# A change to a kernel

A Trainium2 kernel in Tile. Each change is traced through the code before it is run; then its result is given, and at the end why.

## The inputs

From the reference program:

~~~python
D_MODEL = 1024
BATCH = 1
SEQ = 1024
DEPTH = 1
D_MIX = D_MODEL
ATTN_HEADS = 8
ATTN_KV_HEADS = 2
ATTN_HEAD_DIM = 64
ATTN_GROUP = ATTN_HEADS // ATTN_KV_HEADS
WINDOW = 128
BLOCK = 128
N_BUCKETS = 32
MAX_DISTANCE = 128
GDN_HEADS = 4
GDN_HEAD_DIM = 128
CONV_K = 5
CHUNK = 64
N_DIR = 2
D_FF = 4 * D_MODEL
EPS = 1e-6
ATTN_Q = ATTN_HEADS * ATTN_HEAD_DIM
ATTN_KV = ATTN_KV_HEADS * ATTN_HEAD_DIM
GDN_W = GDN_HEADS * GDN_HEAD_DIM
D_IN = ATTN_Q + 2 * ATTN_KV + 4 * GDN_W + 2 * N_DIR * GDN_HEADS
SPLIT_POINTS = (ATTN_Q,
                ATTN_Q + ATTN_KV,
                ATTN_Q + 2 * ATTN_KV,
                ATTN_Q + 2 * ATTN_KV + 3 * GDN_W,
                ATTN_Q + 2 * ATTN_KV + 4 * GDN_W,
                ATTN_Q + 2 * ATTN_KV + 4 * GDN_W + N_DIR * GDN_HEADS)
kernel_name = "hymba_swa_gdn_relu2_encoder"
_drawn_inputs = setup_inputs
def setup_inputs(seed: int = 0) -> dict:
    key = jax.random.key(seed)
    ks = jax.random.split(key, 16)
    nrm = lambda k, shape, scale: jax.random.normal(k, shape, dtype=jnp.float32) * scale
    gain = lambda k, shape: 1.0 + 0.02 * jax.random.normal(k, shape, dtype=jnp.float32)
    dt = jnp.exp(jax.random.uniform(ks[7], (DEPTH, N_DIR, GDN_HEADS), minval=math.log(1e-3), maxval=math.log(1e-1)))
    return {
        "x": nrm(ks[0], (BATCH, SEQ, D_MODEL), 1.0),
        "norm_mix_w": gain(ks[1], (DEPTH, D_MODEL)),
        "w_in": nrm(ks[2], (DEPTH, D_MODEL, D_IN), D_MODEL ** -0.5),
        "rel_bias": nrm(ks[3], (N_BUCKETS, ATTN_HEADS), 0.5),
        "attn_sink": nrm(ks[4], (DEPTH, ATTN_HEADS), 1.0),
        "conv_w": nrm(ks[5], (DEPTH, CONV_K, 3 * GDN_W), CONV_K ** -0.5),
        "gdn_a_log": jnp.log(jax.random.uniform(ks[6], (DEPTH, N_DIR, GDN_HEADS), minval=1.0, maxval=16.0)),
        "gdn_dt_bias": dt + jnp.log(-jnp.expm1(-dt)),
        "gdn_norm_w": gain(ks[8], (DEPTH, GDN_HEAD_DIM)),
        "w_out": nrm(ks[9], (DEPTH, D_MIX, D_MODEL), D_MIX ** -0.5),
        "norm_ffn_w": gain(ks[10], (DEPTH, D_MODEL)),
        "w_ffn_in": nrm(ks[11], (DEPTH, D_MODEL, D_FF), D_MODEL ** -0.5),
        "w_ffn_out": nrm(ks[12], (DEPTH, D_FF, D_MODEL), D_FF ** -0.5),
        "norm_final_w": gain(ks[13], (D_MODEL,)),
    }
def setup_inputs(seed=0):
    import zlib
    import numpy as np
    out = dict(_drawn_inputs(seed))
    spreads = {}
    factors = {'norm_mix_w': 3.943,
     'attn_sink': 64.0,
     'gdn_norm_w': 6.504,
     'norm_ffn_w': 11.493,
     'norm_final_w': 20.031,
     'rel_bias': 3.047}
    for name, (base, spread) in spreads.items():
        noise = np.random.default_rng([zlib.crc32(name.encode()), seed]).standard_normal(out[name].shape)
        drawn = base * np.exp(spread * noise) if base else spread * noise
        out[name] = __import__('jax').numpy.asarray(drawn.astype(out[name].dtype))
    for name, factor in factors.items():
        out[name] = (out[name] * factor).astype(out[name].dtype)
    return out
~~~

## The kernel

This version passes the check below. Parts that the changes do not touch are left out, as marked.

~~~python
import contextlib
import itertools
import numpy as np
import concourse.bass as bass
import concourse.tile as tile
from concourse import mybir
from concourse.masks import make_identity
F32 = mybir.dt.float32
F32R = mybir.dt.float32r
BF16 = mybir.dt.bfloat16
AF = mybir.ActivationFunctionType
ALU = mybir.AluOpType
AX = mybir.AxisListType
P = 128
SEQ = 1024
D = 1024
NT = SEQ // P
NK = D // P
HALF = 512
GH = 4
DFF = 4096
EPS = 1e-6
WINDOW = 128
NBUCKETS = 32
MAXDIST = 128
NEG = -1e30
C_AQ, C_AK, C_AV = 0, 512, 640
C_GQ, C_GK, C_GV, C_Z, C_AB = 768, 1280, 1792, 2304, 2816
SECOND = ("P1", "P2", "P6", "P5", "P7", "P3", "P4")
SECOND_RIGHT = {"P1": "B11", "P2": "B21", "P6": "T2", "P5": "T1", "P7": "T3", "P3": "B22", "P4": "N4"}
def bucket_onehot():
# ... lines 32 to 43 left out
    return out
def weave(*streams):
    live = [[0.0, i, g, w] for i, (g, w) in enumerate(streams)]
    while live:
        s = min(live, key=lambda e: (e[0], e[1]))
        try:
            v = next(s[2])
            s[0] += v / s[3]
            yield v
        except StopIteration:
            live.remove(s)
def run(gen):
    for _ in gen:
        pass
def chain(*gens):
    for g in gens:
        yield from g
class Block:
    def __init__(self, tc, io):
        self.tc, self.nc, self.io = tc, tc.nc, io
        self.n = 0
    def name(self, tag):
        self.n += 1
        return f"{tag}_{self.n}"
    def buf(self, tag, bufs, shape, dt=F32):
        return self.pool.tile(list(shape), dt, name=self.name(tag), tag=tag, bufs=bufs)
    def pg(self, shape=(P, SEQ), dt=F32):
        return self.buf("pg", 24, shape, dt)
    def dbl(self, shape=(P, 2, SEQ), dt=F32):
        return self.buf("dbl", 2, shape, dt)
    def sc(self, shape=(P, SEQ), dt=F32):
        return self.buf("sc", 4, shape, dt)
    def wr(self, shape=(P, 4, 256), dt=F32):
        return self.buf("wr", 4, shape, dt)
    def wh(self, shape=(P, SEQ), dt=F32R):
        return self.buf("wh", 3, shape, dt)
    def wl(self, shape=(P, SEQ), dt=F32R):
        return self.buf("wl", 3, shape, dt)
    def pt(self, shape=(P, HALF), dt=F32):
        return self.buf("pt", 12, shape, dt)
    def small(self, shape, bufs=12, tag="sm", dt=F32):
        return self.few.tile(list(shape), dt, name=self.name(tag), tag=tag, bufs=bufs)
    def ps(self, tag, shape=(P, HALF)):
        return self.psum.tile(list(shape), F32, name=self.name(tag), tag=tag, bufs=4)
    def split(self, raw, h, l, eng=None):
        nc = self.nc
        a = nc.scalar.copy(out=h, in_=raw)
        b = (eng or nc.gpsimd).tensor_tensor(out=l, in0=raw, in1=h.bitcast(F32), op=ALU.subtract)
        return [a.ins, b.ins]
    def behind(self, instructions):
        stack = contextlib.ExitStack()
        for i in instructions:
            stack.enter_context(self.tc.issue_after(i))
        return stack
    def mm3(self, ps, wh, wl, xh, xl, first, last, onto=False):
        nc = self.nc
        nc.tensor.matmul(ps, wh, xh, start=first, stop=False, skip_group_check=onto)
        nc.tensor.matmul(ps, wh, xl, start=False, stop=False, skip_group_check=onto)
        return nc.tensor.matmul(ps, wl, xh, start=False, stop=last, skip_group_check=onto)
    def setup(self):
        nc, io, c = self.nc, self.io, self.const
        t = lambda name, shape, dt=F32: c.tile(list(shape), dt, name=name)
# ... lines 106 to 119 left out
        ps = self.ps("psB", (P, 77))
# ... lines 121 to 124 left out
        self.w_mix, self.w_ffn, self.w_gdn = cols[:, 60:68], cols[:, 68:76], cols[:, 76:77]
    def setup2(self):
        nc, io, c = self.nc, self.io, self.const
        t = lambda name, shape, dt=F32: c.tile(list(shape), dt, name=name)
# ... lines 129 to 155 left out
        self.ssk, self.irk, self.rk2 = (self.head.tile([P, GH, NT], F32, name=n) for n in ("ssk", "irk", "rk2"))
        self.ssq = t("ssq", (P, GH, NT))
    def rstd(self, ss, out):
        nc = self.nc
        nc.gpsimd.tensor_scalar(out=ss, in0=ss, scalar1=1.0 / D, scalar2=EPS, op0=ALU.mult, op1=ALU.add)
        nc.gpsimd.tensor_tensor(out=out, in0=ss, in1=self.nhalf_exp[:, :1], op=ALU.pow)
    def load_x(self, t):
        x = self.pg((P, D))
        self.nc.sync.dma_start(out=x, in_=self.io["x"][0, t * P:(t + 1) * P, :])
        return x
    def norm_rows(self, x, dst=None):
        nc = self.nc
        ss, rs = self.small((P, 1)), self.small((P, 1))
        xs = dst if dst is not None else x
        scr = self.pt((P, D), BF16)
        nc.scalar.activation(out=scr, in_=x, func=AF.Square, accum_out=ss)
        self.rstd(ss, rs)
        nc.vector.tensor_scalar(out=xs, in0=x, scalar1=rs, scalar2=None, op0=ALU.mult)
        return xs
    def transpose_row(self, row, i, ps, k):
        self.nc.tensor.transpose(ps[:, i * P:(i + 1) * P], row[:, k * P:(k + 1) * P], self.ident)
    def split_rows(self, ps, w, k, out):
        nc = self.nc
        t = self.pg((P, 2, HALF), F32R)
        nc.scalar.activation(out=t[:, 0], in_=ps, func=AF.Copy, scale=w[:, k:k + 1])
        nc.vector.scalar_tensor_tensor(out=t[:, 1], in0=ps, scalar=w[:, k:k + 1], in1=t[:, 0].bitcast(F32),
                                       op0=ALU.mult, op1=ALU.subtract)
        out.append(t)
    def transpose_split(self, rows, w, pstag, out):
        for k in range(NK):
            ps = self.ps(pstag)
            for i in range(4):
                self.transpose_row(rows[i], i, ps, k)
            self.split_rows(ps, w, k, out)
            yield 0.5
    def transpose_first(self, rows, w, out):
        ps = [self.ps("psA" if k < 4 else "psB") for k in range(NK)]
        for i in range(4):
            for k in range(NK):
                self.transpose_row(rows[i], i, ps[k], k)
        for k in range(NK):
            self.split_rows(ps[k], w, k, out)
    def load_w(self, srcs):
        raws = []
        for kh in range(2):
            raw = self.wr()
            for sl, ap in srcs(kh):
                self.nc.sync.dma_start(out=raw[:, :, sl], in_=ap)
            raws.append(raw)
        return raws
    def w_cols(self, w, c0, n):
        return lambda kh: [(slice(0, n), w[kh * 512:(kh + 1) * 512, c0:c0 + n].rearrange("(k p) c -> p k c", p=P))]
    def split_w(self, raws, view):
        h, l = self.wh((P, NK, P)), self.wl((P, NK, P))
        for kh in range(2):
            self.split(view(raws[kh]), h[:, 4 * kh:4 * kh + 4, :], l[:, 4 * kh:4 * kh + 4, :])
        return h, l
    def gemm(self, ws, xs, pstag):
        ps = self.ps(pstag)
        for k in range(NK):
            self.mm3(ps, ws[0][:, k, :], ws[1][:, k, :], xs[k][:, 0], xs[k][:, 1], k == 0, k == NK - 1)
        return ps
    def pair(self, raws, order=None):
        ws = []
        for half in range(2):
            for i in range(2):
                if half == 0:
                    ws.append(self.split_w(raws, lambda r: r[:, :, i * P:(i + 1) * P]))
                yield i, half, self.gemm(ws[i], self.xt[half], "psA")
    def load_ab(self):
        raw = self.wr((P, NK, 16))
        self.nc.sync.dma_start(out=raw, in_=self.io["w_in"][0, :, C_AB:C_AB + 16].rearrange("(k p) c -> p k c", p=P))
        return raw
    def proj_ab(self, raw):
        nc = self.nc
        wt = self.wh((P, 2, NK, 32))
        whl, whz = wt[:, 0], wt[:, 1]
        nc.scalar.copy(out=whl[:, :, 0:16], in_=raw)
        nc.gpsimd.tensor_tensor(out=whl[:, :, 16:32], in0=raw, in1=whl[:, :, 0:16].bitcast(F32), op=ALU.subtract)
        nc.vector.tensor_copy(out=whz[:, :, 0:16], in_=whl[:, :, 0:16].bitcast(F32))
        zero = self.small((P, NK * 16), bufs=1, tag="zab")
        nc.gpsimd.memset(zero, 0.0)
        nc.vector.tensor_copy(out=whz[:, :, 16:32], in_=zero.rearrange("p (k c) -> p k c", k=NK))
        ab = self.sc((32, SEQ))
        for half in range(2):
            ps = self.ps("psA")
            for k in range(NK):
                x = self.xt[half][k]
                nc.tensor.matmul(ps[:32, :], whl[:, k, :], x[:, 0], start=k == 0, stop=False)
                nc.tensor.matmul(ps[:32, :], whz[:, k, :], x[:, 1], start=False, stop=k == NK - 1)
            nc.vector.tensor_copy(out=ab[:, half * HALF:(half + 1) * HALF], in_=ps[:32, :])
            yield
        ps = self.ps("psB", (P, NT, 32))
# ... lines 249 to 254 left out
    def gates(self, ps):
        nc = self.nc
        c = self.const
        mk = lambda name: c.tile([P, NT, 8], F32, name=name)
        tmp = lambda: self.small((P, NT, 8), bufs=6, tag="gt")
        vt = nc.vector
        bc = lambda a: a.unsqueeze(1).to_broadcast([P, NT, 8])
        u, nb = tmp(), tmp()
        vt.tensor_tensor(out=u, in0=ps[:, :, 0:8], in1=bc(self.dtb), op=ALU.add)
# ... lines 264 to 296 left out
        nc.scalar.activation(out=self.egl, in_=gps[:, 1], func=AF.Exp)
        vt.tensor_tensor(out=self.ew, in0=gps[:, 1], in1=gc2, op=ALU.subtract)
        nc.scalar.activation(out=self.ew, in_=self.ew, func=AF.Exp)
        tp = self.ps("psB", (64, P))
        nc.tensor.transpose(tp, gc2.rearrange("p c x -> p (c x)"), self.ident)
        rr = self.sc((64, 2, P))
        part = self.small((64, 3, P), bufs=1, tag="gparts", dt=BF16)
        nc.scalar.copy(out=part[:, 0, :], in_=tp)
        vt.tensor_copy(out=rr[:, 0, :], in_=part[:, 0, :])
        vt.tensor_tensor(out=rr[:, 1, :], in0=tp, in1=rr[:, 0, :], op=ALU.subtract)
        vt.tensor_copy(out=part[:, 1, :], in_=rr[:, 1, :])
        vt.tensor_copy(out=rr[:, 0, :], in_=part[:, 1, :])
        vt.tensor_tensor(out=part[:, 2, :], in0=rr[:, 1, :], in1=rr[:, 0, :], op=ALU.subtract)
        self.grow = c.tile([P, GH, P], BF16, name="grow")
        nc.gpsimd.memset(self.grow, 0.0)
        for r in range(3):
            nc.sync.dma_start(out=self.gcd[r], in_=part[:, r, :])
        nc.sync.dma_start(out=self.grow[0:48], in_=self.gcd.rearrange("r (a h) t -> (r a) h t", h=GH))
        self.cc, self.w2 = mk("cc"), mk("w2")
    def conv_silu(self, ct, raw, out):
        nc = self.nc
        acc = self.sc((P, SEQ)) if out is None else out
        w = self.conv[:, ct, :]
        nc.vector.tensor_scalar(out=acc, in0=raw[:, 2:2 + SEQ], scalar1=w[:, 2:3], scalar2=None, op0=ALU.mult)
        for j in (0, 1, 3, 4):
            nc.vector.scalar_tensor_tensor(out=acc, in0=raw[:, j:j + SEQ], scalar=w[:, j:j + 1], in1=acc,
                                           op0=ALU.mult, op1=ALU.add)
        nc.scalar.activation(out=acc, in_=acc, func=AF.Silu)
        return acc
    def proj_conv(self, c0, kind, raws=None):
        nc = self.nc
        for p in range(2):
            if raws is None:
                raws = self.load_w(self.w_cols(self.io["w_in"][0], c0 + 256 * p, 256))
            bufs = []
            for i, half, ps in self.pair(raws):
                if half == 0:
                    raw = self.sc((P, SEQ + P))
                    nc.gpsimd.memset(raw[:, 0:2], 0.0)
                    nc.gpsimd.memset(raw[:, SEQ + 2:SEQ + 4], 0.0)
                    bufs.append(raw)
                raw = bufs[i]
                nc.scalar.copy(out=raw[:, 2 + half * HALF:2 + (half + 1) * HALF], in_=ps)
                yield 5.2
                if half == 1:
                    h = 2 * p + i
                    ct = {"q": 0, "k": 4, "v": 8}[kind] + h
                    if kind == "k":
                        if i == 0:
                            both = self.dbl()
                        out = both[:, i]
                    else:
                        out = None if kind == "v" else self.pg()
                    out = self.conv_silu(ct, raw, out)
                    getattr(self, "head_" + kind)(h, out)
            raws = None
    def transposed(self, src, half, tag="psB"):
        nc = self.nc
        ps = self.ps(tag, (P, 4, P))
        for i in range(4):
            o = half * HALF + i * P
            nc.tensor.transpose(ps[:, i, :], src[:, o:o + P], self.ident)
        return ps
    def sumsq(self, ps, dst):
        scr = self.small((P, P), bufs=2, tag="scr")
        for i in range(4):
            self.nc.scalar.activation(out=scr, in_=ps[:, i, :], func=AF.Square, accum_out=dst[:, i:i + 1])
# ... lines 364 to 367 left out
        for half in range(2):
# ... lines 369 to 381 left out
    def head_q(self, h, out):
        self.qT[h] = out
        self.nc.sync.dma_start(out=self.qtd[h], in_=out)
        for half in range(2):
            ps = self.transposed(out, half)
            self.sumsq(ps, self.ssq[:, h, 4 * half:4 * half + 4])
    def head_v(self, h, out):
        nc = self.nc
        for half in range(2):
            ps = self.transposed(out, half)
            v = self.pt((P, 4, P))
            sl = slice(4 * half, 4 * half + 4)
            nc.vector.tensor_tensor(out=v, in0=ps, in1=self.irk[:, h, sl].unsqueeze(2).to_broadcast([P, 4, P]), op=ALU.mult)
            nc.sync.dma_start(out=self.kvd[sl, :, 1, h, :].rearrange("c t d -> t c d"), in_=v)
    def proj_z(self):
        nc = self.nc
        for p in range(2):
            raws = self.load_w(self.w_cols(self.io["w_in"][0], C_Z + 256 * p, 256))
            for i, half, ps in self.pair(raws):
                z = self.pt()
                nc.scalar.activation(out=z, in_=ps, func=AF.Silu)
                nc.sync.dma_start(out=self.zd[2 * p + i, :, half * HALF:(half + 1) * HALF], in_=z)
                yield 5.2
    def proj_attn(self):
        nc = self.nc
        w = self.io["w_in"][0]
        raws = self.load_w(self.w_cols(w, C_AK, 256))
        lo, up = slice(0, 64), slice(64, 128)
        self.kh, self.kl = [self.pg(dt=F32R) for _ in range(2)], [self.pg(dt=F32R) for _ in range(2)]
        for v, o in enumerate((up, lo)):
            nc.vector.tensor_copy(out=self.kl[v][o, :], in_=self.zero[o, :].to_broadcast([64, SEQ]))
        self.va = self.pg((P, NT, P))
        for i, half, ps in self.pair(raws):
            tok = slice(half * HALF, (half + 1) * HALF)
            t = self.pt()
            nc.vector.tensor_copy(out=t, in_=ps)
            if i == 0:
                swap = self.pt()
                nc.sync.dma_start(out=swap[up, :], in_=t[lo, :])
                nc.sync.dma_start(out=swap[lo, :], in_=t[up, :])
                for v, (r, o) in enumerate(((lo, up), (up, lo))):
                    nc.scalar.copy(out=self.kh[v][r, tok], in_=t[r, :])
                    nc.scalar.copy(out=self.kh[v][o, tok], in_=swap[o, :])
                    nc.gpsimd.tensor_tensor(out=self.kl[v][r, tok], in0=t[r, :], in1=self.kh[v][r, tok].bitcast(F32),
                                            op=ALU.subtract)
            else:
                pv = self.transposed(t, 0)
                nc.vector.tensor_copy(out=self.va[:, 4 * half:4 * half + 4, :], in_=pv)
            yield 5.2
        for kv in range(2):
            raws = self.load_w(self.w_cols(w, C_AQ + 256 * kv, 256))
            for i, half, ps in self.pair(raws):
                q, qh = self.pt(), self.pt(dt=F32R)
                nc.vector.tensor_scalar(out=q, in0=ps, scalar1=0.125, scalar2=None, op0=ALU.mult)
                nc.scalar.copy(out=qh, in_=q)
                nc.gpsimd.tensor_tensor(out=q, in0=q, in1=qh.bitcast(F32), op=ALU.subtract)
                for part, t in enumerate((qh.bitcast(F32), q)):
                    nc.sync.dma_start(out=self.qad[kv, part, i, :, half * HALF:(half + 1) * HALF], in_=t)
                if i == 1 and half == 0:
                    self.qs.append(self.query(0, kv))
                yield 5.2
    def bias_rows(self):
        nc = self.nc
        rb = self.small((NBUCKETS + 1, 8), bufs=1, tag="rb")
        nc.gpsimd.memset(rb[NBUCKETS:NBUCKETS + 1, :], 1.0)
        nc.sync.dma_start(out=rb[0:NBUCKETS, :], in_=self.io["rel_bias"])
        oh = self.pt((NBUCKETS + 1, 512))
        nc.sync.dma_start(out=oh, in_=self.io["onehot"])
        ps = self.ps("psB")
        nc.tensor.matmul(ps[:8, :], rb, oh, start=True, stop=True)
        row = self.pt((8, 512))
        nc.vector.tensor_copy(out=row, in_=ps[:8, :])
        nc.sync.dma_start(out=self.biasd, in_=row.unsqueeze(1).to_broadcast([8, 32, 512]))
    def bias_table(self):
        self.bias = []
        for b in range(4):
            t = self.pg((P, 2, 3 * P))
            for m in range(4):
                src = bass.AP(tensor=self.biasd.tensor,
                              offset=self.biasd.offset + 2 * b * 32 * 512 + P - 1 - 32 * m,
                              ap=[[511, 32], [32 * 512, 2], [1, 3 * P]])
                self.nc.scalar.dma_start(out=t[32 * m:32 * m + 32], in_=src)
            self.bias.append(t)
    def attn_scores(self, n, kv, mx, q, mk):
        nc = self.nc
        lo, hi = max(n - 1, 0), min(n + 2, NT)
        width, boff = (hi - lo) * P, (lo - (n - 1)) * P
        tiles = []
        for gp in range(2):
            s = mk((P, 2, 3 * P))
            for i in range(2):
                g = 2 * gp + i
                head = 4 * kv + g
                ps = self.ps("psA")
                keys = slice(lo * P, hi * P)
                nc.tensor.matmul(ps[:, :width], q[:, g, :], self.kh[kv][:, keys], start=True, stop=False)
                nc.tensor.matmul(ps[:, :width], q[:, g, :], self.kl[kv][:, keys], start=False, stop=True)
                nc.vector.tensor_tensor_reduce(out=s[:, i, :width], in0=ps[:, :width],
                                               in1=self.bias[head // 2][:, head % 2, boff:boff + width],
                                               op0=ALU.add, op1=ALU.max, scale=1.0, scalar=-3e38,
                                               accum_out=mx[:, g:g + 1])
            tiles.append(s)
        nm, es, sm = (self.small((P, 4), tag="nm", bufs=12) for _ in range(3))
        ns = self.nsink[:, 4 * kv:4 * kv + 4]
        nc.vector.scalar_tensor_tensor(out=nm, in0=mx, scalar=-1.0, in1=ns, op0=ALU.mult, op1=ALU.min)
        nc.vector.tensor_tensor(out=es, in0=nm, in1=ns, op=ALU.subtract)
        nc.scalar.activation(out=es, in_=es, func=AF.Exp)
        for g in range(4):
# ... lines 490 to 498 left out
    def attn_transpose(self, tiles, kbs):
        nc = self.nc
        out = []
        for j in range(len(kbs)):
            ps = self.ps("psA", (P, 4, P))
            for g in range(4):
                nc.tensor.transpose(ps[:, g, :], tiles[g // 2][:, g % 2, j * P:(j + 1) * P], self.ident)
            pt = self.pt((P, 4, P))
            nc.scalar.copy(out=pt, in_=ps)
            out.append(pt)
        return out
    def attn_value(self, n, pts, kbs):
        nc = self.nc
        ps = self.ps("psA")
        last = len(kbs) - 1
        for j in range(last, -1, -1):
            for kv in (1, 0):
                nc.tensor.matmul(ps[64 * kv:64 * kv + 64, :], self.va[:, kbs[j], 64 * kv:64 * kv + 64],
                                 pts[kv][j].rearrange("p g q -> p (g q)"), start=j == last, stop=j == 0)
        o = self.pt()
        nc.vector.tensor_copy(out=o, in_=ps)
        nc.sync.dma_start(out=self.mad[n], in_=o)
    def query(self, n, kv):
        q = self.pt((P, 4, P), F32R)
        for part in range(2):
            o = 64 * (kv ^ part)
            src = self.qad[kv, part, :, :, n * P:(n + 1) * P].rearrange("i (g c) t -> c (i g) t", c=64)
            self.nc.sync.dma_start(out=q[o:o + 64].bitcast(F32), in_=src)
        return q
    def attention(self):
        steps = [(n, kv) for n in range(NT) for kv in range(2)]
        qs = self.qs
        open_, pts = [], []
        def close():
            n, kv, tiles, kbs = open_.pop(0)
            pts.append(self.attn_transpose(tiles, kbs))
            yield 1.3
            if kv == 1:
                self.attn_value(n, pts[:], kbs)
                pts.clear()
                yield 2.6
        for i, (n, kv) in enumerate(steps):
            mk = self.pg if i % 3 == 2 else self.wr
            open_.append((n, kv, *self.attn_scores(n, kv, self.small((P, 4), tag="nm", bufs=12), qs.pop(0), mk)))
            if i + 2 < len(steps):
                qs.append(self.query(*steps[i + 2]))
            yield 1.3
            if len(open_) > 2:
# ... lines 547 to 549 left out
    def prep(self):
        nc = self.nc
        self.diag = [self.pg((P, 32, 32)) for _ in range(2)]
        for c in range(NT):
            sl = slice(c * P, (c + 1) * P)
            gg, kq = self.ps("psB", (P, GH, P)), self.ps("psB", (P, GH, P))
            for h in range(GH):
                nc.tensor.matmul(gg[:, h, :], self.kT[h][:, sl], self.kT[h][:, sl], start=True, stop=True)
            for h in range(GH):
                nc.tensor.matmul(kq[:, h, :], self.kT[h][:, sl], self.qT[h][:, sl], start=True, stop=True)
            for d in range(2):
                dec, at = self.pt((P, GH, P)), self.pt((P, GH, P))
                rows = self.ps("psB", (P, GH, P))
                i = 2 * c + d
                nc.tensor.matmul(rows, self.selb[:, i:i + 1].to_broadcast([P, P]), self.grow, start=True, stop=False)
                nc.tensor.matmul(rows, self.identb, self.maskb[d].unsqueeze(1).to_broadcast([P, GH, P]),
                                 start=False, stop=True)
                for h in range(GH):
                    i = 4 * d + h
                    nc.scalar.activation(out=dec[:, h, :], in_=rows[:, h, :], func=AF.Exp,
                                         bias=self.ngc[:, c, i:i + 1])
                for h in range(GH):
                    i = 4 * d + h
                    nc.vector.scalar_tensor_tensor(out=at[:, h, :], in0=dec[:, h, :],
                                                   scalar=self.cc[:, c, i:i + 1], in1=gg[:, h, :],
                                                   op0=ALU.mult, op1=ALU.mult)
                for q in range(4):
                    r = slice(32 * q, 32 * q + 32)
                    nc.scalar.copy(out=self.diag[d][r, :, 4 * c:4 * c + 4].rearrange("p i h -> p h i"),
                                   in_=at[r, :, r])
                nc.sync.dma_start(out=self.atd[c, :, d], in_=at)
                nc.vector.tensor_tensor(out=dec, in0=dec, in1=kq, op=ALU.mult)
                nc.sync.dma_start(out=self.pd[c, :, d], in_=dec)
                yield 1.5
    def eliminate(self):
        nc = self.nc
        m, t = self.dbl((P, 2, 32, 32)), self.dbl((P, 2, 32, 32))
        for d in range(2):
            nc.vector.transpose(out=m[:, d].rearrange("p a b -> p b a") if d else m[:, d], in_=self.diag[d])
        nc.gpsimd.memset(t.rearrange("p d a b -> p (d a b)"), 0.0)
        nc.gpsimd.memset(t.rearrange("p d a b -> p d (a b)")[:, :, 0:1024:33], 1.0)
        elim = self.pt((P, 2 * 256))
        yield 1.1
        for k in range(31):
            rr, xx = slice(k + 1, 32), slice(0, k + 1)
            nr, nx = 31 - k, k + 1
            tmp = elim[:, :2 * nr * nx].rearrange("p (d a b) -> p d a b", d=2, a=nr)
            nc.vector.tensor_tensor(out=tmp, in0=m[:, :, rr, k:k + 1].to_broadcast([P, 2, nr, nx]),
                                    in1=t[:, :, k:k + 1, xx].to_broadcast([P, 2, nr, nx]), op=ALU.mult)
            nc.vector.tensor_tensor(out=t[:, :, rr, xx], in0=t[:, :, rr, xx], in1=tmp, op=ALU.subtract)
            yield 0.8
        self.tdiag = t
    def diag_blocks(self):
        nc = self.nc
        for d in range(2):
            a, b = self.sc((P, 32, 32)), self.sc((P, 32, 32))
            nc.vector.transpose(out=b, in_=self.tdiag[:, d])
            nc.vector.transpose(out=a, in_=self.tdiag[:, d].rearrange("p i x -> p x i"))
            self.ct[d], self.ctt[d] = (b, a) if d else (a, b)
            yield 2.4
    def invert(self, tt, steps):
        nc = self.nc
        blk = lambda q: slice(32 * q, 32 * q + 32)
        ct, ctt = self.ct, self.ctt
        pairs = (((0, 1), (2, 3)), ((1, 0), (3, 2)))
        sub = ((0, 1), (3, 2))
        lo, hi = slice(0, 64), slice(64, 128)
        ends = ((lo, hi), (hi, lo))
        flat = lambda a: a.rearrange("p c h x -> p (c h) x")
        for i in steps:
            ns = slice(8 * i, 8 * i + 8)
            at = []
            both = self.dbl((P, 2, 2, GH, P))
            for d in range(2):
                a = both[:, d]
                nc.sync.dma_start(out=a, in_=self.atd[2 * i:2 * i + 2, :, d].rearrange("c p h x -> p c h x"))
                at.append(flat(a))
                mk = {(0, 1): self.wh, (0, 2): self.wl}.get((d, i))
                tt[d][i] = mk((P, 2, GH, P), F32) if mk else self.pg((P, 2, GH, P))
                nc.gpsimd.memset(tt[d][i].rearrange("p c h x -> p (c h x)"), 0.0)
            t = [flat(tt[d][i]) for d in range(2)]
            def diagonal(d):
                for q in range(4):
                    out, src = t[d][blk(q), :, blk(q)], ctt[d][blk(q), :, ns].rearrange("p x n -> p n x")
                    nc.vector.tensor_copy(out=out, in_=src) if d else nc.scalar.copy(out=out, in_=src)
            px = self.ps("psB", (P, 8, 32))
            for n in range(8):
# ... lines 637 to 641 left out
            x32 = self.pt((P, 8, 32))
            moved = nc.scalar.copy(out=x32, in_=px)
            yield 1.4
            diagonal(1)
# ... lines 646 to 657 left out
            for d in range(2):
# ... lines 659 to 662 left out
                for q in (a, b):
                    c = slice(32 * (q % 2), 32 * (q % 2) + 32)
                    nc.scalar.copy(out=t64[blk(q), :, c], in_=ct[d][blk(q), :, ns].rearrange("p x n -> p n x"))
                nc.gpsimd.memset(t64[blk(a), :, 32 * (b % 2):32 * (b % 2) + 32], 0.0)
                nc.vector.tensor_scalar(out=t64[blk(b), :, 32 * (a % 2):32 * (a % 2) + 32], in0=py[blk(b)], scalar1=-1.0,
# ... lines 668 to 687 left out
            yield 1.8
    def scan(self, d, tt, between={}):
        nc = self.nc
        order = range(NT) if d == 0 else range(NT - 1, -1, -1)
        groups = [slice(a, a + 2) for a in range(0, GH, 2)]
        state = None
        for step, c in enumerate(order):
# ... lines 695 to 714 left out
            def product(g, left, right):
                ps = self.ps("psB", (P, 2, P))
                for h in range(g.start, g.stop):
                    nc.tensor.matmul(ps[:, h - g.start, :], left(h), right[:, h, :], start=True, stop=True)
                return ps
            def heads(g):
                return [(h, h - g.start, 4 * d + h) for h in range(g.start, g.stop)]
            def col(a, g):
                return a[:, c, 4 * d + g.start:4 * d + g.stop].unsqueeze(2).to_broadcast([P, 2, P])
# ... lines 724 to 765 left out
            yield 2.6
    def load_wout(self, part, ks=range(4)):
        nc = self.nc
        w = self.io["w_out"][0]
        for k in (4 * part + i for i in ks):
            raw = self.pg()
            h, l = (self.wh(), self.wl()) if k < 3 else (self.pg(dt=F32R), self.pg(dt=F32R))
            if k < 4:
                for kv in range(2):
                    r = (4 * kv + k) * 64
                    nc.sync.dma_start(out=raw[64 * kv:64 * kv + 64, :], in_=w[r:r + 64, :])
            else:
                nc.sync.dma_start(out=raw, in_=w[k * P:(k + 1) * P, :])
            nc.scalar.copy(out=h, in_=raw)
            for eng, sl in ((nc.gpsimd, slice(0, 512)), (nc.vector, slice(512, 1024))):
                eng.tensor_tensor(out=l[:, sl], in0=raw[:, sl], in1=h[:, sl].bitcast(F32), op=ALU.subtract)
            self.wo[part][k % 4] = (h, l)
            yield 0.1
    def out_gemm(self, h, mh, ml, wo):
        nc = self.nc
        for nh in range(2):
            sl = slice(nh * HALF, (nh + 1) * HALF)
            ps = self.ps("psA")
            for j, k in enumerate((3, 0, 1, 2)):
                m = self.mm3(ps, mh[:, k, :], ml[:, k, :], wo[k][0][:, sl], wo[k][1][:, sl], j == 0, j == 3)
            self.summing = m.ins
            nc.vector.tensor_tensor(out=h[:, sl], in0=h[:, sl], in1=ps, op=ALU.add)
            yield 2.6
    def out_attn(self):
        while len(self.wo[0]) < 4:
            yield 0.5
        for c in range(NT - 1, -1, -1):
            mix = self.wr((P, 4, P))
            self.nc.sync.dma_start(out=mix, in_=self.mad[c].rearrange("p (g q) -> p g q", g=4))
            mh, ml = self.pt((P, 4, P), F32R), self.pt((P, 4, P), F32R)
            self.split(mix, mh, ml)
            self.h[c] = self.load_x(c)
            yield from self.out_gemm(self.h[c], mh, ml, self.wo[0])
# ... lines 804 to 819 left out
        ps = self.ps("psA", (P, GH, P))
# ... lines 821 to 841 left out
    def out_and_tokens(self, out):
        tokens, blocks = self.tokens_second(), iter((0, 1, 2, 2, 2, 1))
        for v in out:
            yield v
            if v > 1:
                yield from itertools.islice(tokens, next(blocks, 0))
        yield from tokens
    def norm_h(self, c):
        self.rows[c] = self.norm_rows(self.h[c], self.sc((P, D)) if c < 4 else None)
    def norm_half(self, half):
        for c in range(4 * half + 3, 4 * half - 1, -1):
            if c not in self.rows:
                self.norm_h(c)
    def token_block(self, rows, k):
        ps = self.ps("psB")
        with self.tc.issue_after(self.summing):
            for i in range(4):
                self.transpose_row(rows[i], i, ps, k)
        return ps
    def operand(self, name, raw, dve):
        if name == "T2":
            if len(self.X[name]) % 2 == 0:
                self.t2 = self.dbl((P, 2, 2, HALF), F32R)
            t = self.t2[:, len(self.X[name]) % 2]
        else:
            t = self.pg((P, 2, HALF), F32R)
        self.nc.scalar.copy(out=t[:, 0], in_=raw)
        (self.nc.vector if dve else self.nc.gpsimd).tensor_tensor(out=t[:, 1], in0=raw, in1=t[:, 0].bitcast(F32),
                                                                  op=ALU.subtract)
        self.X[name].append(t)
# ... lines 872 to 921 left out
    def load_w1(self, g):
        return self.load_w(self.w_cols(self.io["w_ffn_in"][0], 256 * g, 256))
    PRODUCTS = {"P1": ("A11", "B11", "wh"), "P2": ("A12", "B21", "wl"), "P6": ("S2", "T2", "sc"),
                "P5": ("S1", "N1", "sc"), "P7": ("S3", "T3", "wh"), "P3": ("S4", "B22", "wl"),
                "P4": ("A22", "N4", "sc")}
    def columns(self, raws, early=0):
        nc, v = self.nc, self.nc.vector
        a = {f"A{i + 1}{kh + 1}": raws[kh][:, :, i * P:(i + 1) * P] for i in range(2) for kh in range(2)}
        ops = {}
        def take(*names):
            for p in names:
                src, _, tag = self.PRODUCTS[p]
                t = getattr(self, tag)((P, 2, 4, P), F32R)
                ops["split"] = self.split(a[src], t[:, 0], t[:, 1])
                ops[p] = t
        a["S1"] = self.pt((P, 4, P))
        v.scalar_tensor_tensor(out=a["S1"], in0=a["A21"], scalar=-1.0, in1=a["A22"], op0=ALU.mult, op1=ALU.subtract)
        a["S3"] = a["A21"]
        v.tensor_tensor(out=a["S3"], in0=a["A11"], in1=a["A21"], op=ALU.subtract)
        if early:
            take("P7")
        if early == 2:
            a["S2"], a["S4"] = self.pt((P, 4, P)), self.pt((P, 4, P))
        else:
            take("P1", "P2")
            a["S2"], a["S4"] = a["A11"], a["A12"]
        v.scalar_tensor_tensor(out=a["S2"], in0=a["S1"], scalar=-1.0, in1=a["A11"], op0=ALU.mult, op1=ALU.subtract)
        s4 = v.tensor_tensor(out=a["S4"], in0=a["A12"], in1=a["S2"], op=ALU.subtract)
        if early:
            take("P3")
            return ops, take
        take("P6", "P5", "P7", "P3", "P4")
        ops["split"].append(s4.ins)
        return ops
    def product(self, ps, ops, p, first=True):
        x, o = self.X[self.PRODUCTS[p][1]], ops[p]
        for k in range(4):
            self.mm3(ps, o[:, 0, k], o[:, 1, k], x[k][:, 0], x[k][:, 1], first and k == 0, k == 3, not first)
    def add_to(self, in0, in1, out=None):
        out = in1 if out is None else out
        self.nc.vector.tensor_tensor(out=out, in0=in0, in1=in1, op=ALU.add)
        return out
    def copied(self, ps):
        t = self.pt()
        self.nc.scalar.copy(out=t, in_=ps)
        return t
    def act(self, c):
        self.nc.scalar.activation(out=c, in_=c, func=AF.Relu)
        self.nc.scalar.activation(out=c, in_=c, func=AF.Square)
        return c
    def keep(self, g, p, t):
        self.nc.scalar.dma_start(out=self.sd[g, SECOND.index(p)], in_=t)
    def early(self, ops):
        d, c = self.ps("psA"), self.ps("psA")
        self.product(d, ops, "P7")
        yield 2.8
        x7 = self.copied(d)
        self.product(c, ops, "P3")
        yield 2.8
        ops["early"] = d, c, x7
    def pair_products(self, g, ops, then={}):
        v = self.nc.vector
        tag = "psB" if "early" in ops else ("psA", "psB")[g % 2]
        a, b = self.ps(tag), self.ps(tag)
        self.product(a, ops, "P1")
# ... lines 987 to 1013 left out
        v.tensor_tensor(out=s1, in0=a21, in1=a22, op=ALU.add)
        v.tensor_tensor(out=a21, in0=a11, in1=a21, op=ALU.subtract)
        v.tensor_tensor(out=s2, in0=s1, in1=a11, op=ALU.subtract)
        self.keep(g, "P5", s1)
        self.keep(g, "P7", a21)
        self.keep(g, "P6", s2)
        self.product(d, ops, "P4", False)
        a12 = self.act(self.add_to(d, u2))
        v.tensor_tensor(out=s4, in0=a12, in1=s2, op=ALU.subtract)
        self.keep(g, "P2", a12)
        self.keep(g, "P3", s4)
    def load_second(self, n, part):
        out = []
        for k in range(4):
            t = (self.wr if part == 0 else (self.wh, self.wl, self.sc, self.sc)[k])((P, 2, HALF), F32)
            f = (2 * (4 * n + k) + part) * P
            self.nc.sync.dma_start(out=t, in_=self.io["w_ffn_out"][0, f:f + P, :].rearrange("p (h c) -> p h c", h=2))
            out.append({f"B{part + 1}{h + 1}": t[:, h] for h in range(2)})
        return out
    def second_operands(self, n, w2, p):
        nc, v = self.nc, self.nc.vector
        left, right = [], []
        for k in range(4):
            s = self.pg((P, 2, HALF), F32R)
            raw = s[:, 1].bitcast(F32)
            nc.sync.dma_start(out=raw, in_=self.sd[4 * n + k, SECOND.index(p)])
            nc.scalar.copy(out=s[:, 0], in_=raw)
            v.tensor_tensor(out=s[:, 1], in0=raw, in1=s[:, 0].bitcast(F32), op=ALU.subtract)
            left.append(s)
        for k in range(4):
            b = w2[k]
            t = self.pg((P, 2, HALF), F32R)
            if p == "P6":
                b["T1"] = b["B11"]
                v.tensor_tensor(out=b["T1"], in0=b["B12"], in1=b["B11"], op=ALU.subtract)
                b["T2"] = self.pt()
                v.tensor_tensor(out=b["T2"], in0=b["B22"], in1=b["T1"], op=ALU.subtract)
            if p == "P5":
                b["T3"], b["N4"] = b["B12"], b["B21"]
                v.tensor_tensor(out=b["T3"], in0=b["B22"], in1=b["B12"], op=ALU.subtract)
                v.tensor_tensor(out=b["N4"], in0=b["B21"], in1=b["T2"], op=ALU.subtract)
            self.split(b[SECOND_RIGHT[p]], t[:, 0], t[:, 1])
            right.append(t)
        return left, right
    def load_h(self, half, side):
        sl = slice(side * HALF, (side + 1) * HALF)
        for t in range(4 * half, 4 * half + 4):
            self.nc.sync.dma_start(out=self.h[t][:, sl], in_=self.hd[t][:, sl])
    def second_products(self, n, p, left, right, banks, last):
        nc = self.nc
        bank, tag = {"P1": ("a", "psA"), "P2": ("b", "psB"), "P5": ("c", "psB"), "P7": ("d", "psA"), "P6": ("a", None),
                     "P3": ("c", None), "P4": ("d", None)}[p]
        lo, hi = slice(0, HALF), slice(HALF, D)
        for i in range(4):
            ps = banks[bank, i] = self.ps(tag) if tag else banks[bank, i]
            tk = slice(i * P, (i + 1) * P)
            for k in range(4):
                self.mm3(ps, left[k][:, 0, tk], left[k][:, 1, tk], right[k][:, 0], right[k][:, 1],
                         tag is not None and k == 0, k == 3, tag is None)
            u2 = self.u2[i // 2][:, i % 2]
            if p == "P6" and n == 0:
                nc.scalar.copy(out=u2, in_=ps)
                continue
            dst = {"P1": self.h[i][:, lo], "P2": self.h[i][:, lo], "P6": u2, "P5": self.h[4 + i][:, hi],
                   "P7": self.h[4 + i][:, hi], "P3": self.h[i][:, hi], "P4": self.h[4 + i][:, lo]}[p]
            if p == "P4" and last and i == 3:
                self.finish_last(7, ps)
                continue
            nc.vector.tensor_tensor(out=dst, in0=dst, in1=ps, op=ALU.add)
            if last and p == "P6":
                for d in (self.h[i][:, hi], self.h[4 + i][:, hi], self.h[4 + i][:, lo]):
                    nc.gpsimd.tensor_tensor(out=d, in0=d, in1=u2, op=ALU.add)
            if last and p in ("P3", "P4"):
                self.finish(i if p == "P3" else 4 + i)
    def finish_last(self, t, ps):
        nc = self.nc
        lo, hi = slice(0, HALF), slice(HALF, D)
        h = self.h[t]
        ss, rs = self.small((P, 2)), self.small((P, 1))
        scr, hw, o = self.pt((P, HALF), BF16), [self.pt(), self.pt()], [self.pt(), self.pt()]
        nc.scalar.activation(out=scr, in_=h[:, hi], func=AF.Square, accum_out=ss[:, 1:2])
        nc.gpsimd.tensor_tensor(out=hw[1], in0=h[:, hi], in1=self.w_fin[:, hi], op=ALU.mult)
# ... lines 1096 to 1101 left out
        nc.vector.tensor_scalar(out=o[1], in0=hw[1], scalar1=rs, scalar2=None, op0=ALU.mult)
        for i, sl in enumerate((lo, hi)):
            (nc.scalar, nc.sync)[i].dma_start(out=self.io["out"][0, t * P:(t + 1) * P, sl], in_=o[i])
    def finish(self, t):
        nc = self.nc
        ss, rs = self.small((P, 1)), self.small((P, 1))
        scr = self.pt((P, D), BF16)
        nc.scalar.activation(out=scr, in_=self.h[t], func=AF.Square, accum_out=ss)
        self.rstd(ss, rs)
        o = self.wr((P, D))
        nc.vector.scalar_tensor_tensor(out=o, in0=self.h[t], scalar=rs, in1=self.w_fin, op0=ALU.mult, op1=ALU.mult)
        nc.sync.dma_start(out=self.io["out"][0, t * P:(t + 1) * P, :], in_=o)
    def build(self):
        tc, nc = self.tc, self.nc
        with (
            tc.tile_pool(name="head", bufs=1) as self.head,
            tc.tile_pool(name="pool", bufs=1) as self.pool,
            tc.tile_pool(name="const", bufs=1) as self.const,
            tc.tile_pool(name="few", bufs=1) as self.few,
            tc.tile_pool(name="psum", bufs=1, space=bass.MemoryType.PSUM) as self.psum,
            tc.tile_pool(name="dram", bufs=1, space=bass.MemoryType.DRAM) as dram,
        ):
            d = lambda name, shape: dram.tile(list(shape), F32, name=name)
            self.biasd = d("biasd", (8, 32, 512))[:]
            self.hd, self.sd = d("hd", (NT, P, D))[:], d("sd", (DFF // 256, 7, P, HALF))[:]
            self.gcd = dram.tile([3, 64, P], BF16, name="gcd")[:]
            self.zd, self.mad = d("zd", (GH, P, SEQ))[:], d("mad", (NT, P, HALF))[:]
            self.qad = d("qad", (2, 2, 2, P, SEQ))[:]
            self.ktd, self.qtd = d("ktd", (GH, P, SEQ))[:], d("qtd", (GH, P, SEQ))[:]
            self.kvd = d("kvd", (NT, P, 2, GH, P))[:]
            self.pd, self.atd = d("pd", (NT, P, 2, GH, P))[:], d("atd", (NT, P, 2, GH, P))[:]
            self.phases()
    def phases(self):
        nc = self.nc
        w = self.io["w_in"][0]
        self.setup()
        xs = [self.load_x(t) for t in range(4)]
        raw_ab = self.load_ab()
        raw_k = self.load_w(self.w_cols(w, C_GK, 256))
        xs += [self.load_x(t) for t in range(4, NT)]
        self.setup2()
        self.kT, self.qT, self.o, self.h = ([None] * NT for _ in range(4))
        self.xt = []
        ab, k = self.proj_ab(raw_ab), self.proj_conv(C_GK, "k", raw_k)
        for half in range(2):
            rows = [self.norm_rows(xs[4 * half + i]) for i in range(4)]
            self.xt.append([])
            if half == 0:
                self.transpose_first(rows, self.w_mix, self.xt[half])
                next(ab)
            else:
                run(weave((itertools.islice(k, 2), 10.4),
                          (self.transpose_split(rows, self.w_mix, "psB", self.xt[half]), 4.0)))
                next(ab)
        run(ab)
        run(k)
        run(self.proj_conv(C_GQ, "q"))
        self.sq2 = self.const.tile([P, GH, NT], F32, name="sq2")
        nc.vector.tensor_scalar(out=self.sq2, in0=self.ssq, scalar1=EPS, scalar2=float(P), op0=ALU.add, op1=ALU.mult)
        nc.vector.reciprocal(out=self.sq2, in_=self.sq2)
        self.bias_rows()
        tt = [[None] * 4, [None] * 4]
        self.ct, self.ctt = [None, None], [None, None]
        self.kc, self.qc = [None] * 4, [None] * 4
        self.qs = []
        self.wo, self.hnt, self.scanned, self.summed, self.rows = [{}, {}], [None, None], set(), [], {}
        run(weave((chain(self.proj_conv(C_GV, "v"), self.proj_z(), self.proj_attn()), 145.0),
                  (chain(self.prep(), self.eliminate(), self.diag_blocks(), self.invert(tt, (0, 1))), 100.0)))
        self.bias_table()
        self.X = {n: [] for n in ("B11", "B21", "B22", "N1", "T2", "T3", "N4")}
        cols, rest = {}, {}
        def output():
            yield from self.attention()
            yield from self.out_attn()
            cols[0], rest[0] = self.columns(self.load_w1(0), 1)
            out = self.out_all(range(NT - 1, -1, -1))
            while len(self.summed) < 4:
                yield next(out)
            yield from self.out_and_tokens(out)
        w_attn = {3: self.load_wout(0, (0,)), 5: self.load_wout(0, (1,)), 7: self.load_wout(0, (3,))}
        w_gdn = {1: self.load_wout(1, (0,)), 2: self.load_wout(1, (1, 2)), 4: self.load_wout(1, (3,))}
        run(weave((output(), 100.0),
                  (chain(self.invert(tt, (2, 3)), self.scan(0, tt[0], w_attn), self.load_wout(0, (2,)),
                         self.scan(1, tt[1], w_gdn)), 95.0)))
        ng = DFF // 256
        self.norm_half(0)
        cols[1], rest[1] = self.columns(self.load_w1(1), 2)
        run(weave((chain(self.early(cols[0]), self.early(cols[1])), 10.0), (self.tokens_first(), 12.0)))
        rest[0]("P6", "P5", "P4")
        steps = [(n, p) for n in range(ng // 4) for p in SECOND]
        ops, banks, w2 = {}, {}, {}
        def prepare(i):
            n, p = steps[i]
            if p == "P1" and n:
                w2[n] = self.load_second(n, 0)
                for a, b in zip(w2[n], self.load_second(n, 1)):
                    a.update(b)
            ops[i] = self.second_operands(n, w2[n], p)
        def prepare_behind(i):
            with self.behind(last_split):
                prepare(i)
        def after_p6():
            both = [self.dbl((P, 2, D)) for _ in range(2)]
            self.h[0:4] = [both[i // 2][:, i % 2] for i in range(4)]
            self.load_h(0, 0)
            for a, b in zip(w2[0], self.load_second(0, 1)):
                a.update(b)
        def after_p3():
            self.h[4:8] = [self.pg((P, D)) for _ in range(4)]
            self.u2 = [self.pg((P, 2, HALF)) for _ in range(2)]
            prepare_behind(1)
        for g in range(ng):
            then = {}
            if g == 0:
                rest[1]("P1", "P2", "P6", "P5", "P4")
            elif g + 1 < ng:
                cols[g + 1] = self.columns(self.load_w1(g + 1))
            else:
                w2[0] = self.load_second(0, 0)
                last_split = cols[g]["split"]
                then = {"P2": lambda: prepare_behind(0), "P6": after_p6, "P3": after_p3}
            self.pair_products(g, cols.pop(g), then)
        for i, (n, p) in enumerate(steps):
            if 0 < i and i + 1 < len(steps):
                (prepare_behind if n == 0 else prepare)(i + 1)
            if 0 < i < 4:
                self.load_h(*((1, 1), (0, 1), (1, 0))[i - 1])
            last = n == ng // 4 - 1
            if last and p == "P1":
                self.w_fin = self.wl((P, D), F32)
                nc.sync.dma_start(out=self.w_fin, in_=self.io["norm_final_w"].unsqueeze(0).to_broadcast([P, D]))
            self.second_products(n, p, *ops.pop(i), banks, last)
_INS = ["x", "norm_mix_w", "w_in", "rel_bias", "attn_sink", "conv_w", "gdn_a_log", "gdn_dt_bias", "gdn_norm_w", "w_out",
        "norm_ffn_w", "w_ffn_in", "w_ffn_out", "norm_final_w"]
def kernel(**inputs):
# ... lines 1237 to 1241 left out
    io = {n[3:]: nc.dram_tensor(n, a.shape, mybir.dt.from_np(a.dtype), kind="ExternalInput").ap()
          for n, a in arrays.items()}
    io["out"] = nc.dram_tensor("out", (1, SEQ, D), F32, kind="ExternalOutput").ap()
    with tile.TileContext(nc, schedule_with_timeline_sim=True) as tc:
        Block(tc, io).build()
    r = run_bass_kernel_spmd(nc, [arrays], core_ids=[0])
    return r.results[0]["out"]
~~~

## The check

Each version is built for the chip and then run in the instruction-level simulator with its race detector on. The run must end, and the outputs must be finite and agree with the reference within bounds. A version can fail by a data race, a semaphore race, a deadlock, NaN or inf, wrong values, a read of memory that it has not written, or a refusal by the build. The simulator fills memory that was never written with NaN and refuses most reads of bytes that still belong to an earlier tile. Tile gives a tile its slot at its first write; tiles of one tag take their slots in the order in which the code first writes them, while other ready work may be reordered; a deadlock over slots is found when the kernel is built.

## Change 1, to the kernel above

~~~diff
--- before.py
+++ after.py
@@ -428,18 +428,25 @@
                 pv = self.transposed(t, 0)
                 nc.vector.tensor_copy(out=self.va[:, 4 * half:4 * half + 4, :], in_=pv)
             yield 5.2
-        for kv in range(2):
-            raws = self.load_w(self.w_cols(w, C_AQ + 256 * kv, 256))
-            for i, half, ps in self.pair(raws):
-                q, qh = self.pt(), self.pt(dt=F32R)
-                nc.vector.tensor_scalar(out=q, in0=ps, scalar1=0.125, scalar2=None, op0=ALU.mult)
-                nc.scalar.copy(out=qh, in_=q)
-                nc.gpsimd.tensor_tensor(out=q, in0=q, in1=qh.bitcast(F32), op=ALU.subtract)
-                for part, t in enumerate((qh.bitcast(F32), q)):
-                    nc.sync.dma_start(out=self.qad[kv, part, i, :, half * HALF:(half + 1) * HALF], in_=t)
-                if i == 1 and half == 0:
-                    self.qs.append(self.query(0, kv))
-                yield 5.2
+    def proj_query(self, half):
+        nc = self.nc
+        if half == 0:
+            self.wq, self.rq = {}, {}
+        for kv, i in (((0, 0), (0, 1), (1, 0), (1, 1)), ((1, 0), (1, 1), (0, 0), (0, 1)))[half]:
+            if half == 0 and i == 0:
+                self.rq[kv] = self.load_w(self.w_cols(self.io["w_in"][0], C_AQ + 256 * kv, 256))
+            if half == 0 or kv == 0:
+                self.wq[kv, i] = self.split_w(self.rq[kv], lambda r: r[:, :, i * P:(i + 1) * P])
+            ps = self.gemm(self.wq[kv, i], self.xt[half], "psA")
+            q, qh = self.pt(), self.pt(dt=F32R)
+            nc.vector.tensor_scalar(out=q, in0=ps, scalar1=0.125, scalar2=None, op0=ALU.mult)
+            nc.scalar.copy(out=qh, in_=q)
+            nc.gpsimd.tensor_tensor(out=q, in0=q, in1=qh.bitcast(F32), op=ALU.subtract)
+            for part, t in enumerate((qh.bitcast(F32), q)):
+                nc.sync.dma_start(out=self.qad[kv, part, i, :, half * HALF:(half + 1) * HALF], in_=t)
+            if i == 1 and half == 0:
+                self.qs.append(self.query(0, kv))
+            yield 5.2
     def bias_rows(self):
         nc = self.nc
         rb = self.small((NBUCKETS + 1, 8), bufs=1, tag="rb")
@@ -1165,7 +1172,7 @@
         self.kc, self.qc = [None] * 4, [None] * 4
         self.qs = []
         self.wo, self.hnt, self.scanned, self.summed, self.rows = [{}, {}], [None, None], set(), [], {}
-        run(weave((chain(self.proj_conv(C_GV, "v"), self.proj_z(), self.proj_attn()), 145.0),
+        run(weave((chain(self.proj_conv(C_GV, "v"), self.proj_z(), self.proj_attn(), self.proj_query(0)), 145.0),
                   (chain(self.prep(), self.eliminate(), self.diag_blocks(), self.invert(tt, (0, 1))), 100.0)))
         self.bias_table()
         self.X = {n: [] for n in ("B11", "B21", "B22", "N1", "T2", "T3", "N4")}
@@ -1180,9 +1187,10 @@
             yield from self.out_and_tokens(out)
         w_attn = {3: self.load_wout(0, (0,)), 5: self.load_wout(0, (1,)), 7: self.load_wout(0, (3,))}
         w_gdn = {1: self.load_wout(1, (0,)), 2: self.load_wout(1, (1, 2)), 4: self.load_wout(1, (3,))}
-        run(weave((output(), 100.0),
-                  (chain(self.invert(tt, (2, 3)), self.scan(0, tt[0], w_attn), self.load_wout(0, (2,)),
-                         self.scan(1, tt[1], w_gdn)), 95.0)))
+        out = output()
+        run(weave((self.proj_query(1), 20.8), (self.invert(tt, (2, 3)), 14.8), (itertools.islice(out, 12), 18.2)))
+        run(weave((out, 100.0),
+                  (chain(self.scan(0, tt[0], w_attn), self.load_wout(0, (2,)), self.scan(1, tt[1], w_gdn)), 95.0)))
         ng = DFF // 256
         self.norm_half(0)
         cols[1], rest[1] = self.columns(self.load_w1(1), 2)
~~~

### Trace

1. The hunks in order.
 - Hunk 1 cuts the query loop out of `proj_attn` and adds `proj_query(half)`. It stores weights in `self.wq` (tags wh, wl: 3 slots each) and raws in `self.rq` (tag wr: 4 slots). It also uses psA (4 slots), pt, `xt[half]` and the DRAM buffer `qad`.
 - Hunk 2 appends `proj_query(0)` to the first weave.
 - Hunk 3 creates `out = output()`. It weaves `proj_query(1)` (20.8), `invert(tt, (2, 3))` (14.8) and 12 yields of `out` (18.2), then weaves the rest of `out` with the scans.

2. Operands. `gemm`, the scale by 0.125, the copy to F32R and the gpsimd subtract are the earlier instructions. The gpsimd one reads `q` and `qh`, both SBUF; PSUM is read only by `nc.vector.tensor_scalar(out=q, in0=ps...)`. The lambda over `i` is called inside `split_w` at once, so late binding does no harm. Operand legality closes.

3. Half 0 by hand.
 - (0,0): `load_w` makes rq[0], two wr tiles; the split makes wq[0,0].
 - (0,1): split from rq[0].
 - (1,0): `load_w` makes rq[1], two more wr tiles; split.
 - (1,1): split from rq[1], the last read of rq[1].

 The four wr slots now hold rq[0] (2) and rq[1] (2). Rq[0] is read again in half 1, because `if half == 0 or kv == 0` splits it anew. Wq[1,0] and wq[1,1] are read again in half 1 without a new split.

4. Who else holds wh and wl? `mk = {(0, 1): self.wh, (0, 2): self.wl}.get((d, i))` gives tt[0][1] a wh slot and tt[0][2] a wl slot. Tt[0] goes to `scan(0, tt[0], w_attn)`, which runs after the new weave.
 - Tt[0][1] comes in the first weave. Prep is 24, eliminate 25.9, diag_blocks 4.8. If a step of invert is 7.4 (the new weight 14.8 for two), step 1 starts at (54.7 + 7.4)/100 = 0.62. In stream 1 that is 90, inside `proj_attn` (83.2 to 104).
 - Wh in half 0 therefore has two slots to rotate: wq[0,0], wq[0,1], then wq[1,0] on the first and wq[1,1] on the second. Each predecessor is freed by its half-0 gemm, so half 0 itself gets through.
 - At the start of the new weave, wh is tt[0][1], wq[1,0], wq[1,1]: full.
 - wl is wq[1,0], wq[1,1] and one other slot, which tt[0][2] takes in the first invert step.

5. Data in half 0. Is anything read from `qad` before it is written? `self.query(0, kv)` runs at i == 1 with half == 0, when both i of that kv are stored for tokens 0..511. The 12 yields of attention reach step i = 5 (10 yields of 1.3 and 2 of 2.6 are 18.2, which fits that reading of the left-out lines 547 to 549). The prefetch is then at most step 7, n = 3, tokens 384..511: half 0. Half 1 is first needed for step 8, after `proj_query(1)` has ended. This closes.

6. Code order of the new weave. Keys are progress divided by weight; ties go to the stream index.
 - key 0: `proj_query(1)` (1,0), one psA tile; next key 5.2/20.8 = 0.25.
 - key 0: invert step 2, writing tt[0][2] (wl).
 - key 0: attention i=0; next key 1.3/18.2 = 0.071.
 - 0.071: attention i=1.
 - 0.143: attention i=2 (its tiles are pg).
 - 0.214: close of i=0.
 - 0.25: `proj_query(1)` (1,1).
 - 0.5: (0,0), split from rq[0].
 - 0.75: (0,1), split from rq[0], the last read of rq[0].

7. The wr tag along that order. `mk = self.pg if i % 3 == 2 else self.wr`, and `attn_scores` makes two tiles (`for gp in range(2)`). Attention i=0 needs two wr slots, which rq[1] has freed. Attention i=1 needs two more. The remaining two hold rq[0], which is not free before the splits at 0.5 and 0.75. Could i=0's own tiles be freed instead? Their last read is `attn_transpose`, called by the close at 0.214, and it takes psA tiles in code order after those of i=1 and i=2. That route depends on psA.

8. The psA tag. Each g of i=1 makes `ps = self.ps("psA")`; its reader is `tensor_tensor_reduce(out=s[:, i, :width], in0=ps[:, :width], ...)`, which is the first write of `s` for the gp and so needs the wr slot.
 - i=1: four psA tiles take all four slots, after i=0's and that of (1,0) are emptied.
 - None can be emptied: the reduces for g=0 and g=1 write s of gp 0, which has no slot; those for g=2 and g=3 write s of gp 1, later in the same tag.
 - The next psA tiles (i=2, close of i=0, then gemm (1,1) at 0.25) get no slot.

9. Can the rq[0] splits run ahead of this, since ready work may be reordered? Their inputs are ready, so only wh and wl slots matter.
 - Split (0,0): the gemm of (1,0) came before attention in code and gets psA, so wq[1,0] is freed. This split can run early.
 - Split (0,1): a further wh slot is needed. Occupants are tt[0][1] (held for the scan), wq[1,1] (waits for its half-1 gemm) and the new wq[0,0] (waits for its gemm). Both gemms need psA behind i=1.
 - wl is the same, with tt[0][2] as the third holder, its first write earlier in code than these splits.

 Both raws of rq[0] are read by split (0,1), since `split_w` loops `kh in range(2)`; neither is freed by split (0,0) alone.

10. The cycle: s of attention i=1 needs a wr slot → rq[0] must be released → split (0,1) needs a wh slot and a wl slot → gemm (1,1) or the new gemm (0,0) must finish → each needs a psA slot → the reduces of i=1 must empty them → they need s of i=1. No edge depends on timing: tag order is code order. The estimate 0.62 in step 4 does not matter either, because tt[0][1] is written somewhere in the first weave and wl blocks by itself.

11. The remaining place, pg: `xt[1]` (8 tiles) now lives beside the bias table (4), kh and kl (4), va, the tt pieces and two tiles of i=2. Parts of invert and the scan are left out, so this total cannot be formed; it is not needed.

12. Weighing. The dataflow of `qad` and the operands hold. The slot cycle over wr, wh/wl and psA is met when slots are handed out, before any run. The forecast is a deadlock found by the build, during attention step 1 of the new weave.

Verdict before the run: it deadlocks (chance of passing: 4 in 100).

### Result

The version deadlocked.

~~~text
DeadlockException: Deadlock detected!
Tile sc_548_3780 (needed by I-3782, InstDMACopy from kernel.py::719) is waiting for a slot of tag 'sc' of pool 'pool' (bufs=4); all of that tag's slots are held by sc_323_2266, sc_324_2267, sc_327_2298, sc_328_2299.
Tile wr_426_3092 (needed by I-3096, InstCustomDveAnt from kernel.py::486) is waiting for a slot of tag 'wr' of pool 'pool' (bufs=4); all of that tag's slots are held by wr_376_2793, wr_377_2795, wr_415_3054, wr_418_3063.
Tile psA_441_3198 (needed by I-3199, InstMatmult from kernel.py::484) is waiting for a slot of tag 'psA' of pool 'psum' (bufs=4); all of that tag's slots are held by psA_427_3093, psA_428_3097, psA_430_3102, psA_431_3106.
Tile wh_518_3626 (needed by I-3628, InstTensorCopy from kernel.py::90) is waiting for a slot of tag 'wh' of pool 'pool' (bufs=3); all of that tag's slots are held by wh_360_2575, wh_396_2918, wh_482_3424.
If the tiles on a line above must be live at the same time, raise bufs= for their tag or give some of them another tag.
  line 1253, in kernel: with tile.TileContext(nc, schedule_with_timeline_sim=True) as tc:
~~~

## Trying a fix

Steps 7 to 10 found this fault. wr_426_3092 (line 486) is the score tile of attention i=1; wr_376 and wr_377 are rq[0], and psA_441_3198 and wh_518_3626 are the psA and wh links. A repair must put rq[0]'s last split before i=1 in code order.

~~~diff
--- before.py
+++ after.py
@@ -1189,5 +1189,6 @@
         w_gdn = {1: self.load_wout(1, (0,)), 2: self.load_wout(1, (1, 2)), 4: self.load_wout(1, (3,))}
         out = output()
-        run(weave((self.proj_query(1), 20.8), (self.invert(tt, (2, 3)), 14.8), (itertools.islice(out, 12), 18.2)))
+        run(weave((self.proj_query(1), 20.8), (self.invert(tt, (2,)), 7.4)))
+        run(weave((self.invert(tt, (3,)), 7.4), (itertools.islice(out, 12), 18.2)))
         run(weave((out, 100.0),
                   (chain(self.scan(0, tt[0], w_attn), self.load_wout(0, (2,)), self.scan(1, tt[1], w_gdn)), 95.0)))
~~~

All four half-1 gemms now precede attention, so rq[0], both wq pairs and xt[1] have no later use and each slot is freed by earlier code. In pg this also matters: 20 live tiles, three of invert and two of i=2 would make 25 against 24; without xt[1] they make 17. Splitting invert per step likely carries no hidden state. The pt count beside the scan, partly left out, is the main risk. Chance of passing: 83 in 100.

The patched version passed the check.

The run confirms that the slot cycle is gone; it does not test the pg total of 25, an excess in code order that alone proves no deadlock, and the patched version was not run on a chip. The patch cures the fault. It gives up weaving attention with `proj_query(1)` and invert step 2. "A repair must put rq[0]'s last split before i=1" is too strong: keeping rq[0] out of wr would also break this cycle, though that was not tried. That `invert` splits per step was a guess at left-out lines.

## Why change 1 failed

The rule comes from the stated check: a slot is taken at first write, in code order within a tag, so a tile is never released if its release needs a later slot of a tag whose holders cannot be freed until the tile's own waiter gets its slot, and no other holder of that waiter's tag can be freed before then. Before the change, `pair` split and multiplied both halves inside `proj_attn`. No raw or split query weight was live when attention began to take wr slots.

On a chip. The build stops while the instructions are being ordered, so no program exists and nothing reaches a chip.

The trace in hindsight. Steps 7 to 10 decided it, and they hold. Recounted: 16 × 1.5 + (1.1 + 31 × 0.8) + 4.8 = 54.7, and 10 × 1.3 + 2 × 2.6 = 18.2. The name `wh_482`, numbered after `psA_441`, fits only a tile of the half-1 splits and so suggests that split (0,0) ran ahead while split (0,1) could not. `wh_360`, numbered before `wr_376`, fits the placing of tt[0][1] inside `proj_attn`. The `sc` line is likely a consequence: scan comes after `invert` in code.

Step 4's 7.4 per invert step was inferred from a weight, since part of `invert` is left out. Step 5 inferred the yields of `attention` from 18.2. The claim in step 10 that wl "blocks by itself" is not shown by the message. The pg total in step 11 stayed unformed, and the pass of the patched version does not settle it for the old weave.

To carry over. When a change keeps tiles alive into a weave with other phases, list the holders of each shared tag in code order and check that, for each tile that waits for a slot, at least one holder's release does not lead, through any chain of tags, back to that tile.
